# A change to a kernel

A Trainium2 kernel in Tile. Each change is traced through the code before it is run; then its result is given, and at the end why.

## The inputs

From the reference program:

~~~python
D_MODEL = 1024
BATCH = 1
SEQ = 512
DEPTH = 2
HEAD_DIM = 64
GRID_W = 64
BLOCK = 128
NA_HEADS = 8
NA_ROW_K = 8
NA_COL_K = 16
SW_Q_HEADS = 8
SW_KV_HEADS = 2
SW_WINDOW = 128
DIFF_HEADS = 4
N_BRANCH = 3
BRANCH_W = 512
D_FF = 2816
ROPE_THETA = 10000.0
EPS = 1e-6
NEG = -1e30
A_W = NA_HEADS * HEAD_DIM
B_QW = SW_Q_HEADS * HEAD_DIM
B_KVW = SW_KV_HEADS * HEAD_DIM
C_QKW = 2 * DIFF_HEADS * HEAD_DIM
C_VW = DIFF_HEADS * 2 * HEAD_DIM
SPLIT_SIZES = (A_W, A_W, A_W, B_QW, B_KVW, B_KVW, C_QKW, C_QKW, C_VW, N_BRANCH * D_MODEL)
IN_COLS = sum(SPLIT_SIZES)
DEPTH_2 = 1
N_META = 16
NEG_INF = -1e30
SWA_WINDOW = 128
SWA_Q_HEADS = 8
SWA_KV_HEADS = 2
SWA_GROUP = SWA_Q_HEADS // SWA_KV_HEADS
FOX_HEADS = 8
LRU_WIDTH = D_MODEL // 2
LRU_BLOCKS = 8
LRU_BLOCK_DIM = LRU_WIDTH // LRU_BLOCKS
CONV_WIDTH = 4
LRU_C = 8.0
REL_BUCKETS = 32
REL_MAX_DIST = 128
D_FF_2 = ((-(-8 * D_MODEL // 3)) + 255) // 256 * 256
IN_COLS_2 = sum(SPLIT_SIZES_2)
_drawn_inputs = setup_inputs
def setup_inputs(seed=0):
    out = dict(first_inputs(seed))
    for name, value in second_inputs(seed + 1).items():
        if name != "x":
            out[name + "_2"] = value
    return out
def setup_inputs(seed=0):
    import zlib
    import numpy as np
    out = dict(_drawn_inputs(seed))
    spreads = {}
    factors = {'sw_sink': 8.0,
     'rel_bias_table_2': 3.363,
     'norm_mix_2': 4.657,
     'swa_sinks_2': 200.0,
     'conv_b_2': 3.486,
     'lru_b_r_2': 32.579,
     'lru_b_i_2': 8.0,
     'norm_ffn_2': 7.299}
    for name, (base, spread) in spreads.items():
        noise = np.random.default_rng([zlib.crc32(name.encode()), seed]).standard_normal(out[name].shape)
        drawn = base * np.exp(spread * noise) if base else spread * noise
        out[name] = __import__('jax').numpy.asarray(drawn.astype(out[name].dtype))
    for name, factor in factors.items():
        out[name] = (out[name] * factor).astype(out[name].dtype)
    return out
~~~

## The kernel

This version passes the check below. Parts that the changes do not touch are left out, as marked.

~~~python
import math
from contextlib import ExitStack
import numpy as np
import concourse.bass as bass
import concourse.tile as tile
from concourse import mybir
from concourse.masks import make_identity
from concourse._compat import with_exitstack
F32 = mybir.dt.float32
F32R = mybir.dt.float32r
I32 = mybir.dt.int32
AF = mybir.ActivationFunctionType
ALU = mybir.AluOpType
PSUM = bass.MemoryType.PSUM
P = 128
D = 1024
KD = D // P
NX = 512
NM = 16
T = NX + NM
FF = 2816
NF = FF // P
FH = NF // 2
# ... lines 24 to 27 left out
FULL1 = [(NM, T)]
HALF1 = [(NM, 272), (272, T)]
HALF2 = [(0, 272), (272, T)]
BLK = [(0, 16), (16, 144), (144, 272), (272, 400), (400, 528)]
C_QA, C_KA, C_VA, C_QB, C_KB, C_VB, C_QC, C_KC, C_VC, C_GL = (
    0, 512, 1024, 1536, 2048, 2176, 2304, 2816, 3328, 3840)
E_QA, E_KA, E_VA, E_QF, E_KF, E_VF, E_FL, E_XC, E_YC, E_GL = (
# ... lines 35 to 66 left out
def net(ctx: ExitStack, tc: tile.TileContext, A: dict, out: bass.AP):
    nc = tc.nc
    V, S, G, TE = nc.vector, nc.scalar, nc.gpsimd, nc.tensor
    def cols(ap, a, b):
        return ap[:, a:b]
    cp = ctx.enter_context(tc.tile_pool(name="const", bufs=1))
    act = ctx.enter_context(tc.tile_pool(name="act", bufs=1))
    rp = ctx.enter_context(tc.tile_pool(name="raw", bufs=2))
    wp = ctx.enter_context(tc.tile_pool(name="wgt", bufs=3))
    tp = ctx.enter_context(tc.tile_pool(name="tmp", bufs=2))
# ... lines 77 to 79 left out
    pv_ = ctx.enter_context(tc.tile_pool(name="pv", bufs=1, space=PSUM))
    def mbank():
        return pm.tile([P, 512], F32, tag="m", name="m")
    def abank():
        return pa.tile([P, 512], F32, tag="a", name="a")
    def tbank():
        return pt.tile([P, 512], F32, tag="t", name="t")
    def obank():
        return pv_.tile([P, 512], F32, tag="o", name="o")
    ident = cp.tile([P, P], F32, name="ident")
    make_identity(nc, ident)
    ones = cp.tile([P, P], F32, name="ones")
# ... lines 92 to 101 left out
    def tq(tag, bufs=None):
        return tp.tile([P, 272], F32, tag=tag, name=tag, bufs=bufs)
# ... lines 104 to 108 left out
    braw = tp.tile([P, 512], F32, tag="big", name="braw", bufs=2)
# ... lines 110 to 125 left out
    for name, src in (
# ... lines 127 to 131 left out
        ("lru_b_i", A["lru_b_i_2"][0].rearrange("(c p) -> c p", p=P)),
        ("lam", A["lru_lambda_2"][0].rearrange("(c p) -> c p", p=P)),
    ):
        BI[name] = r
        r = rows(braw, r, src)
    nb = r
    for b in range(2, 4):
        nc.sync.dma_start(xt[b], A["x"][0, b * P:(b + 1) * P, :])
    gt = cp.tile([P, ng], F32, name="gt")
    bt = cp.tile([P, nb], F32, name="bt")
    for src, dst, n in ((graw, gt, ng), (braw, bt, nb)):
        ps = tbank()
        TE.transpose(ps[:, :n], src[:n, :P], ident[:n, :n])
        V.tensor_copy(dst, ps[:, :n])
# ... lines 146 to 148 left out
        V.tensor_scalar_mul(gh[:, o:o + 16], gt[:, GI[name]:GI[name] + 16], 0.5)
    bgh = cp.tile([P, 48], F32, name="bgh")
    V.tensor_scalar_mul(bgh, bt[:, BI["b_gate"]:BI["b_gate"] + 48], 0.5)
    def gain(name, l, m):
        return gt[:, GI[name] + 8 * l + m:GI[name] + 8 * l + m + 1]
# ... lines 154 to 174 stand in the diff
            col = r[:, c:c + 1]
            TE.matmul(ps[:, a:b], bass.AP(r.tensor, col.offset, [list(col.ap[0]), [0, P]]),
                      ident[:b - a, :b - a], start=True, stop=True)
        return ps[:, :chunks[-1][1]]
# ... lines 179 to 199 stand in the diff
            for j in range(2):
                for i in range(2):
                    m, b = 2 * m2 + j, (s[0] - NM) // P + i
                    TE.transpose(ps[:, (2 * j + i) * P:(2 * j + i + 1) * P], xt[b][:, m * P:(m + 1) * P], ident)
# ... lines 204 to 213 stand in the diff
    me_ = cp.tile([P, 256], F32, name="me_")
    ms_ = cp.tile([P, 384], F32, name="ms_")
    for dst, nm in ((cos, "c_cos"), (sin, "c_sin"), (mm_, "c_mm"), (me_, "c_me"), (ms_, "c_ms")):
        nc.sync.dma_start(dst, A[nm])
    lamt = cp.tile([P, 4], F32, name="lamt")
# ... lines 219 to 221 left out
    for l in range(2):
        nc.sync.dma_start(sinkn[:, 24 + 8 * l:32 + 8 * l], bcast(A["sw_sink"], 8 * l, 8))
    nc.sync.dma_start(sinkn[:, 40:48], bcast(A["swa_sinks_2"], 0, 8))
    V.tensor_scalar_mul(sinkn[:, 0:24], sinkn[:, 24:48], -1.0)
    subg = cp.tile([P, 2], F32, name="subg")
    for l in range(2):
        li = 0.8 - 0.6 * math.exp(-0.3 * l)
        lt = tp.tile([P, 512], F32, tag="big", name="lt", bufs=2)
        for j, nm in enumerate(("diff_lambda_q1", "diff_lambda_k1", "diff_lambda_q2", "diff_lambda_k2")):
            nc.sync.dma_start(lt[:, 64 * j:64 * j + 64], bcast(A[nm], 64 * l, 64))
        e = tp.tile([P, 2], F32, tag="le", name="le", bufs=1)
        for j in range(2):
            V.tensor_mul(lt[:, 128 * j:128 * j + 64], lt[:, 128 * j:128 * j + 64], lt[:, 128 * j + 64:128 * j + 128])
            V.tensor_reduce(e[:, j:j + 1], lt[:, 128 * j:128 * j + 64], axis=mybir.AxisListType.X, op=ALU.add)
# ... lines 236 to 239 left out
    def load(src):
        k, n = src.shape[0] // P, src.shape[1]
        raw = rp.tile([P, 2048], F32, tag="raw", name="raw")[:, :k * n].rearrange("p (k n) -> p k n", k=k)
        nc.sync.dma_start(raw, src.rearrange("(k p) n -> p k n", p=P))
        return raw
    def halve(hi, lo, raw):
        S.copy(hi, raw)
        V.tensor_sub(lo, raw, hi.bitcast(F32))
    def wtile(k, n=P, pool=None, tag="w", size=1024, bufs=None):
        pool = pool or wp
        return tuple(pool.tile([P, size], F32R, tag=tag + x, name=tag + x, bufs=bufs)[:, :k * n]
                     .rearrange("p (k n) -> p k n", k=k) for x in "hl")
    def split(raw, into=None):
        k, n = raw.shape[1:]
        out_ = []
        for hi, lo in into or [wtile(k, n)]:
            kk = hi.shape[1]
            halve(hi, lo, raw[:, len(out_):len(out_) + kk])
            out_ += [(hi[:, i], lo[:, i]) for i in range(kk)]
        return out_
    def spare(i, k):
        c = HALF1[1][0] + i * P
        return uh[:, :k, c:c + P], ul[:, :k, c:c + P]
    def uop(k, s):
        return uh[:, k, s[0]:s[1]], ul[:, k, s[0]:s[1]]
    def mm3(ps, w, x, ks, first=True, last=True):
        for i, k in enumerate(ks):
            hi, lo = w[i]
# ... lines 268 to 309 stand in the diff
                    for i, (k0, k1) in enumerate(kc):
                        r0 = (fh * FH + k0) * P
                        raw = load(cols(w_dn[r0:(fh * FH + k1) * P, :], ms[0] * P, (ms[1] + 1) * P))
                        for j, m in enumerate(ms):
                            into = spare(i, k1 - k0) if fh == 1 and m == 5 else wtile(k1 - k0, P, fp, "d", 768, 5)
                            W[m, k0] = split(raw[:, :, j * P:(j + 1) * P], [into])
                    groups = [(s, m) for m in ms for s in segs]
                    if fh == 1 and ms[0] == 4:
                        groups = [(s, 4) for s in segs]
                    if fh == 1 and ms[0] == 6:
                        groups = [(s, m) for s in halves for m in (6, 7, 5)]
                    for s, m in groups:
                        ps = mbank()[:, :s[1] - s[0]]
                        for k0, k1 in kc:
                            mm3(ps, W[m, k0], lambda k: (hh[:, k, s[0]:s[1]], hl[:, k, s[0]:s[1]]),
                                range(k0, k1), k0 == 0, k1 == FH)
                        (evac if fh else partial)(m, s, ps)
                        if fh == 1 and m == 5:
                            finish(s)
    def over_halves(s, halves):
        return [(i, hs) for i, hs in enumerate(halves) if hs[0] >= s[0] and hs[1] <= s[1]]
    def merge_unit(n, mp, w_in, gl0, w_br, br_rows, ops, segs, gbias, done):
        rg = load(cols(w_in, gl0 + n * D + mp * 256, gl0 + n * D + mp * 256 + 256))
        rbr = rp.tile([P, 2048], F32, tag="raw", name="rawb")[:, :1024].rearrange("p (k n) -> p k n", k=4)
# ... lines 334 to 341 left out
        for j in range(2):
            m = 2 * mp + j
            js = slice(j * P, (j + 1) * P)
            wg, wb = split(rg[:, :, js]), split(rbr[:, :, js])
            for s in segs:
                nn = s[1] - s[0]
                pg, pb = mbank()[:, :nn], mbank()[:, :nn]
                mm3(pg, wg, lambda k: uop(k, s), range(KD))
                mm3(pb, wb, lambda k: ops(k, s), range(4))
                t = tp.tile([P, 512], F32, tag="big", name="gt_", bufs=2)[:, :nn]
# ... lines 352 to 358 left out
    def out_proj(w_out, mh, ml, off, segs, halves, evac, finish):
# ... lines 360 to 366 left out
        W = {}
# ... lines 368 to 377 left out
        for s in halves:
            for m in (5, 6, 7, 3, 4):
                ps = mbank()[:, :s[1] - s[0]]
                mm3(ps, W[m], lambda k: op(k, s), range(KD))
                evac(m, s, ps)
            finish(s)
    def mix1(l, evac, finish):
        w_in = A["w_in"][l]
        with ExitStack() as st:
            mp_ = st.enter_context(tc.tile_pool(name="mix", bufs=1))
            tl = lambda nm, dt=F32: mp_.tile([P, NX], dt, name=nm, tag=nm)
            xq = [tl("xq%d" % i) for i in range(4)]
            xk = [tl("xk%d" % i) for i in range(4)]
            sq_ = [tl("sq%d" % i) for i in range(4)]
# ... lines 392 to 394 left out
            vs = mp_.tile([P, 4, P], F32, name="vs", tag="vs")
            def work(tag, bufs=3):
                return mp_.tile([P, 512], F32, tag=tag, name=tag, bufs=bufs)
            def wslot():
                return yslot("w", 0, 4)[:, :NX]
# ... lines 400 to 449 stand in the diff
                    hd = 2 * hp + e
                    pe = slice(64 * e, 64 * e + 64)
                    rt = yslot("rt", 4, 2)
                    rpb = A["na_rpb"]
                    for rr in range(8):
                        nc.sync.dma_start(
                            rt[16 * rr:16 * rr + 16, :249],
                            bass.AP(rpb.tensor, rpb.offset + PAD + (16 - l * 8 - hd) * RPB - 256 - (7 - rr) * 31,
# ... lines 458 to 460 left out
                    vm = bass.AP(rt.tensor, base.offset + 248, [list(base.ap[0]), [-16, 2], [-31, 8], [-1, 16]])
                    ve = bass.AP(rt.tensor, base.offset + 240, [list(base.ap[0]), [0, 2], [-31, 8], [-1, 16]])
                    v4 = lambda ap: ap.rearrange("p (j r c) -> p j r c", j=2, r=8)
                    G.tensor_sub(v4(bm[:, :256]), v4(mm_), vm)
                    G.tensor_sub(v4(bm[:, 256:512]), v4(me_), ve)
                    prs = [work("P", 4), work("P", 4)]
                    nm, sm = small("nm"), small("sm")
                    for g in range(4):
                        ps = abank()[:, :256]
                        kv = xk[hp][pe, :]
# ... lines 471 to 481 left out
                    for g2 in range(2):
# ... lines 483 to 491 left out
                        for i in range(2):
                            g = 2 * g2 + i
                            for c in range(2):
                                vt = (0, 3)[c] if g == 0 else g - 1 + c
                                TE.matmul(po[pe, g * P:(g + 1) * P], vn[:, vt, hd * 64:hd * 64 + 64],
                                          ptt[:, (2 * i + c) * P:(2 * i + c + 1) * P], start=c == 0, stop=c == 1)
                mid = lambda ap: ap.rearrange("p (r c) -> p r c", c=64)[:, :, 8:56].rearrange("p r (m i) -> p m r i", m=3)
                edge = lambda ap: ap.rearrange("p (r e i) -> p r e i", r=8, i=8)[:, :, 0::7, :]
                oh, ol = tl("xq%d" % hp, F32R), tl("xk%d" % hp, F32R)
                outs["a", hp] = oh, ol
                for pv, fv in ((po[:, P:].rearrange("p (m r i) -> p m r i", m=3, r=8), mid),
                               (po[:, :P].rearrange("p (r e i) -> p r e i", r=8, e=2), edge)):
                    S.copy(fv(oh), pv)
                    V.tensor_sub(fv(ol), pv, fv(oh.bitcast(F32)))
            def rope(ps, dst, by):
                a, b = wslot(), wslot()
                V.tensor_mul(a, ps, by)
                for q in range(4):
                    nc.sync.dma_start(b[32 * q:32 * q + 32, :], a[32 * (q ^ 1):32 * (q ^ 1) + 32, :])
                G.tensor_mul(b, b, sin)
                V.tensor_mul(a, a, cos)
                V.tensor_add(dst, a, b)
            for hp in range(4):
                na_pair(hp)
            for pr in range(2):
                raw = rp.tile([P, 2048], F32, tag="raw", name="raw").rearrange("p (k n) -> p k n", k=KD)
                for j in range(2):
                    for b in range(2):
# ... lines 520 to 527 stand in the diff
                    vt = wslot()
                    V.tensor_mul(vt, ps, rb[:, NM:])
                    to_tokens(vt, vs)
            project(load(cols(w_in, C_KB, C_KB + 256)), ev_kv)
            def sw_pair(jp):
                po = obank()
                for e in range(2):
                    hd = jp + 4 * e
                    pe = slice(64 * e, 64 * e + 64)
                    nm, sm = small("nm"), small("sm")
                    for n in range(4):
                        k0, k1 = max(0, n - 1), min(4, n + 2)
                        w = (k1 - k0) * P
                        ps = abank()[:, :w]
                        TE.matmul(ps, sq_[jp][pe, n * P:(n + 1) * P], sk[pe, k0 * P:k1 * P], start=True, stop=True)
# ... lines 543 to 545 left out
                        sink = sinkn[:, 8 * l + hd:8 * l + hd + 1]
                        V.tensor_copy(px[:, w:], sink)
                        V.tensor_tensor_reduce(out=pp, in0=ps, in1=ms_[:, mo:mo + w], scale=1.0, scalar=sink,
                                               op0=ALU.add, op1=ALU.min, accum_out=nm[:, n:n + 1])
# ... lines 550 to 553 left out
                        ps = tbank()
                        for c in range(k1 - k0):
                            TE.transpose(ps[:, c * P:(c + 1) * P], pp[:, c * P:(c + 1) * P], ident)
                        ptt = work("pt", 3)
                        S.copy(ptt[:, :w], ps[:, :w])
                        for c in range(k1 - k0):
                            TE.matmul(po[pe, n * P:(n + 1) * P], vs[:, k0 + c, 64 * e:64 * e + 64],
                                      ptt[:, c * P:(c + 1) * P], start=c == 0, stop=c == k1 - k0 - 1)
                oh, ol = tl("sq%d" % jp, F32R), tl("so%d" % jp, F32R)
                outs["b", jp] = oh, ol
                S.copy(oh, po)
                V.tensor_sub(ol, po, oh.bitcast(F32))
            for jp in range(4):
                sw_pair(jp)
            dq = [tl("dq%d" % i) for i in range(4)]
# ... lines 569 to 579 stand in the diff
                project(raw, ev)
            def diff_head(hd):
                po = obank()
                for n in range(4):
                    prs = [work("P", 4), work("P", 4)]
                    nm, sm = small("nm"), small("sm")
                    for t in range(2):
                        pe = slice(64 * t, 64 * t + 64)
                        ps = abank()
                        TE.matmul(ps, dq[hd][pe, n * P:(n + 1) * P], dk[hd][pe, :], start=True, stop=True)
# ... lines 590 to 595 left out
                    V.scalar_tensor_tensor(pr_, pr_, sm[:, 0:1], prs[1], ALU.mult, ALU.subtract)
                    ps = tbank()
                    for c in range(4):
                        TE.transpose(ps[:, c * P:(c + 1) * P], pr_[:, c * P:(c + 1) * P], ident)
                    ptt = work("pt", 3)
                    S.copy(ptt, ps)
                    for c in range(4):
                        TE.matmul(po[:, n * P:(n + 1) * P], vn[:, c, hd * P:(hd + 1) * P], ptt[:, c * P:(c + 1) * P],
                                  start=c == 0, stop=c == 3)
                dq[hd], dk[hd] = tl("dq%d" % hd), tl("dk%d" % hd)
                V.tensor_copy(dq[hd], po)
                S.activation(dk[hd], po, AF.Square)
            for hd in range(4):
# ... lines 609 to 615 stand in the diff
                outs["c", hd] = oh, ol
                S.copy(oh, rr)
                V.tensor_sub(ol, rr, oh.bitcast(F32))
            gb = lambda n, m: bgh[:, 24 * l + 8 * n + m:24 * l + 8 * n + m + 1]
            mk = lambda b: (lambda k, s: tuple(o[:, s[0] - NM:s[1] - NM] for o in outs[b, k]))
            for n, (ops, br, done) in enumerate(((mk("a"), None, "first"), (mk("b"), "gqa", ""), (mk("c"), None, ""))):
                for mp in range(4):
                    merge_unit(n, mp, w_in, C_GL, A["w_branch"][l, n], br, ops, FULL1, gb, done)
            mh = [tl("%s%d" % (t, i), F32R) for t in ("xq", "xk") for i in range(4)]
            ml = [tl("%s%d" % (t, i), F32R) for t in ("sq", "so") for i in range(4)]
            out_proj(A["w_out"][l], mh, ml, NM, FULL1, HALF1, evac, finish)
    def log_sigmoid(x, shape, tag):
# ... lines 628 to 631 left out
        S.activation(a, a, AF.Tanh, scale=1.0 / 16)
        V.tensor_scalar(b, a, -1.0, 1.0, ALU.mult, ALU.add)
# ... lines 634 to 636 left out
        for _ in range(3):
# ... lines 638 to 648 left out
        V.scalar_tensor_tensor(x, c, -2.0, a, ALU.mult, ALU.add)
    def mix2(evac, finish):
        w_in = A["w_in_2"][0]
        with ExitStack() as st:
            mp_ = st.enter_context(tc.tile_pool(name="mix2", bufs=1))
            tl = lambda nm, dt=F32: mp_.tile([P, T], dt, name=nm, tag=nm)
            outs = {}
            xc = [tl("xc%d" % i) for i in range(4)]
# ... lines 657 to 660 left out
            ak = tl("ak")
            vf = mp_.tile([P, 5, NX], F32, name="vf", tag="vf")
            va = mp_.tile([P, 5, P], F32, name="va", tag="va")
            def work(tag, bufs=3, n=T):
                return mp_.tile([P, n], F32, tag=tag, name=tag, bufs=bufs)
# ... lines 666 to 681 stand in the diff
                for b in range(4):
                    a0, a1 = BLK[b + 1]
                    TE.transpose(ps[:, b * P:(b + 1) * P], src[:, a0:a1], ident)
                V.tensor_copy(dst[:, 1:, :], ps.rearrange("p (b f) -> p b f", b=4))
                ps = tbank()
                TE.transpose(ps[:NM, :P], src[:, :NM], ident)
# ... lines 688 to 695 stand in the diff
            project(load(cols(w_in, E_FL, E_FL + 8)),
                    lambda j, ps, s: V.tensor_mul(cum[:8, s[0]:s[1]], ps, rb[:8, s[0]:s[1]]))
            V.tensor_scalar_add(cum[:8, :], cum[:8, :], fb[:8, 0:1])
            lsg = small("lsg", 4, 1)
            V.tensor_copy(lsg, bt[:, BI["lam"]:BI["lam"] + 4])
            log_sigmoid(lsg, (P, 4), "lsa")
            V.tensor_scalar_mul(lsg, lsg, -4.0)
            for c in range(4):
                x3 = yslot("l0", 0, 1)
                V.tensor_scalar(x3, xc[c], bias("conv_w", 12 + c), bias("conv_b", c), ALU.mult, ALU.add)
                for d in range(1, 4):
                    V.scalar_tensor_tensor(x3[:, d:], xc[c][:, :T - d], bias("conv_w", 4 * (3 - d) + c), x3[:, d:],
                                           ALU.mult, ALU.add)
                gates = []
                for nm_, wn, bn in ((1, "lru_w_r_2", "lru_b_r"), (2, "lru_w_i_2", "lru_b_i")):
                    bd = mp_.tile([P, P], F32, tag="bd", name="bd", bufs=1)
                    V.memset(bd, 0.0)
                    for e in range(2):
                        nc.sync.dma_start(bd[64 * e:64 * e + 64, 64 * e:64 * e + 64], A[wn][0, 2 * c + e])
                    g_ = yslot("l%d" % nm_, nm_, 1)
                    for s in HALF2:
# ... lines 717 to 720 left out
                rg, ig = gates
# ... lines 722 to 745 left out
            for pr in range(2):
# ... lines 747 to 751 left out
                def ev(j, ps, s):
                    if s[0] == 0:
                        vts[j] = yslot("vt", 4, 2)
                    V.tensor_mul(vts[j][:, s[0]:s[1]], ps, rb[:, s[0]:s[1]])
                    if s[1] == T:
                        to_tokens(vts[j], vf[:, :, (2 * pr + j) * P:(2 * pr + j + 1) * P])
                project(raw, ev)
            for pr in range(2):
                raw = rp.tile([P, 2048], F32, tag="raw", name="raw").rearrange("p (k n) -> p k n", k=KD)
# ... lines 761 to 767 left out
            def ev_kv(j, ps, s):
                if j == 0:
                    V.tensor_mul(ak[:, s[0]:s[1]], ps, rb[:, s[0]:s[1]])
                    return
                if s[0] == 0:
                    vts[0] = yslot("vt", 4, 2)
                V.tensor_mul(vts[0][:, s[0]:s[1]], ps, rb[:, s[0]:s[1]])
                if s[1] == T:
                    to_tokens(vts[0], va)
# ... lines 777 to 787 left out
            def fox_pair(hp):
                po = obank()
                o0 = small("o0", NM, 2)
                for e in range(2):
                    hd = 2 * hp + e
                    hs = slice(hd * 64, hd * 64 + 64)
# ... lines 794 to 801 left out
                    for n, (a0, a1) in enumerate(BLK):
# ... lines 803 to 807 left out
                        parts = [(0, a0, cb[:q, :a0]), (a0, a1, cd)] if n else [(0, a1, cd)]
# ... lines 809 to 815 left out
                        for i, (b0, b1, by) in enumerate(parts):
                            src = ps2[:, :P] if wide and i else ps[:q, b0:b1]
# ... lines 818 to 831 left out
                        ps, c0 = (tbank(), 0) if wide else (ps, n * P)
                        TE.transpose(ps[:NM, c0:c0 + q], pr_[:q, :NM], ident[:q, :q])
                        S.copy(ptt[:NM, :q], ps[:NM, c0:c0 + q])
                        dst = po[pe, a0 - NM:a1 - NM] if n else abank()[pe, :NM]
# ... lines 836 to 847 left out
            def swa_pair(jp):
                po = obank()
                o0 = small("o0", NM, 2)
                for e in range(2):
                    hd = jp + 4 * e
# ... lines 853 to 857 left out
                    for n, (a0, a1) in enumerate(BLK):
# ... lines 859 to 873 left out
                        dst = po[pe, a0 - NM:a1 - NM] if n else abank()[pe, :NM]
# ... lines 875 to 883 left out
                        for i, b in enumerate(blks):
                            kk = BLK[b][1] - BLK[b][0]
                            if n <= 1:
                                S.copy(ptt[:kk, i * P:i * P + q], ps[:kk, i * P:i * P + q])
                            TE.matmul(dst, va[:kk, b, 64 * e:64 * e + 64], ptt[:kk, i * P:i * P + q],
                                      start=i == 0, stop=i == len(blks) - 1)
                        if n == 0:
                            S.copy(o0[pe, :], dst)
                oh, ol = tl("aq%d" % jp, F32R), ao[:, jp, :]
                outs["a", jp] = oh, ol
                for pv, a0, a1 in ((o0, 0, NM), (po, NM, T)):
                    S.copy(oh[:, a0:a1], pv)
                    V.tensor_sub(ol[:, a0:a1], pv, oh[:, a0:a1].bitcast(F32))
# ... lines 897 to 899 left out
            mk = lambda b: (lambda k, s: tuple(o[:, s[0]:s[1]] for o in outs[b, k]))
            for n, ops, br, done in ((2, mk("c"), None, "first"), (1, mk("b"), None, ""), (0, mk("a"), "gqa", "")):
                for mp in range(4):
                    merge_unit(n, mp, w_in, E_GL, A["w_branch_2"][0, n], br, ops, HALF2, lambda n, m: 0.0, done)
            mh = [tl("%s%d" % (t, i), F32R) for t in ("xc", "yc") for i in range(4)]
# ... lines 905 to 915 stand in the diff
        def evac(m, s, ps):
            if add:
                V.tensor_add(y[:, m, s[0]:s[1]], ps, y[:, m, s[0]:s[1]])
            else:
                V.tensor_copy(y[:, m, s[0]:s[1]], ps)
            note(y, m, s, HALF1)
        return evac
    def finish_y(gpost, gpre, meta=False):
# ... lines 924 to 930 stand in the diff
                G.tensor_add(h[:, m, a:b], h[:, m, a:b], u[:, :b - a])
# ... lines 932 to 964 stand in the diff
                V.scalar_tensor_tensor(ot, banks[c, m4], r[:, c:c + 1], yflat[:, 512 * m4:512 * m4 + 512],
                                       ALU.mult, ALU.mult)
                c0 = t0 - NM + c * P
                nc.sync.dma_start(out[0, c0:c0 + P, 512 * m4:512 * m4 + 512], ot)
    gn = lambda name, l=0: (lambda m: gain(name, l, m))
    ghalf = lambda name, l: (lambda m: gh[:, GH[name] + 8 * l + m:GH[name] + 8 * l + m + 1])
    for l in range(2):
        ffn(A["ffn1_w_gu"][l], A["ffn1_w_down"][l], FULL1, HALF1, part_y, evac_y(True),
            finish_y(ghalf("ffn1_post_g", l), gn("mix_pre_g", l)))
        mix1(l, evac_y(False), finish_y(gn("mix_post_g", l), gn("ffn2_pre_g", l)))
        if l == 1:
            mt = tp.tile([P, 512], F32, tag="big", name="mt", bufs=2)
            for i in range(2):
                nc.sync.dma_start(mt[32 * i:32 * i + NM, :], A["meta_tokens_2"][:, 512 * i:512 * i + 512])
            for m in range(KD):
                ps = tbank()
                p0 = 32 * (m // 4)
                TE.transpose(ps[:, :NM], mt[p0:p0 + NM, m % 4 * P:(m % 4 + 1) * P], ident[p0:p0 + NM, p0:p0 + NM])
                V.tensor_copy(h[:, m, :NM], ps[:, :NM])
        nxt = gn("norm_mix_2") if l else gn("ffn1_pre_g", 1)
        ffn(A["ffn2_w_gu"][l], A["ffn2_w_down"][l], FULL1, HALF1, part_y, evac_y(True),
# ... lines 986 to 994 stand in the diff
    "w_out", "mix_post_g", "ffn2_pre_g", "ffn2_w_gu", "ffn2_w_down", "ffn2_post_g", "meta_tokens_2",
    "rel_bias_table_2", "norm_mix_2", "w_in_2", "swa_sinks_2", "fox_forget_bias_2", "conv_w_2", "conv_b_2",
    "lru_w_r_2", "lru_b_r_2", "lru_w_i_2", "lru_b_i_2", "lru_lambda_2", "w_branch_2", "w_out_2", "norm_ffn_2",
    "w_ffn_in_2", "w_ffn_out_2", "norm_final_2",
]
def kernel(**inputs):
# ... lines 1001 to 1004 left out
    data = {n: np.ascontiguousarray(inputs[n]) for n in _INS}
# ... lines 1006 to 1011 left out
    o = nc.dram_tensor("out_0_dram", (1, NX, D), F32, kind="ExternalOutput").ap()
# ... lines 1013 to 1016 left out
~~~

## The check

Each version is built for the chip and then run in the instruction-level simulator with its race detector on. The run must end, and the outputs must be finite and agree with the reference within bounds. A version can fail by a data race, a semaphore race, a deadlock, NaN or inf, wrong values, a read of memory that it has not written, or a refusal by the build. The simulator fills memory that was never written with NaN and refuses most reads of bytes that still belong to an earlier tile. Tile gives a tile its slot at its first write; tiles of one tag take their slots in the order in which the code first writes them, while other ready work may be reordered; a deadlock over slots is found when the kernel is built.

## Change 1, to the kernel above

~~~diff
--- before.py
+++ after.py
@@ -154,21 +154,22 @@
     def bias(name, i):
         return bt[:, BI[name] + i:BI[name] + i + 1]
     rb = act.tile([P, T], F32, name="rb")
-    def rs_small(acc, chunks, n):
+    def add_up(ps, sq, chunks, first, last):
+        for c, (a, b) in enumerate(chunks):
+            TE.matmul(ps[:b - a, c:c + 1], sq[:, a:b], ones[:, 0:1], start=first and c == 0,
+                      stop=last and c == len(chunks) - 1)
+    def rs_small(ps, chunks, n):
         cn, nc_ = chunks[0][1] - chunks[0][0], len(chunks)
-        ps = abank()
-        for c, (a, b) in enumerate(chunks):
-            TE.matmul(ps[:cn, c:c + 1], acc[:, a:b], ones[:, 0:1], start=True, stop=True)
         t4 = tp.tile([P, 16], F32, tag="rs", name="rs", bufs=2)
         v, w, r, q = (t4[:cn, 4 * i:4 * i + nc_] for i in range(4))
         V.tensor_scalar(v, ps[:cn, :nc_], 1.0 / n, EPS, ALU.mult, ALU.add)
-        V.tensor_scalar_mul(w, v, -0.5)
         V.tensor_scalar(r.bitcast(I32), v.bitcast(I32), 1, None, ALU.arith_shift_right)
         V.tensor_scalar(r.bitcast(I32), r.bitcast(I32), -1.0, float(0x5F3759DF), ALU.mult, ALU.add)
-        for _ in range(3):
-            V.tensor_mul(q, r, r)
-            V.tensor_mul(q, q, w)
-            V.scalar_tensor_tensor(r, q, 1.5, r, ALU.add, ALU.mult)
+        V.tensor_mul(q, r, r)
+        V.tensor_mul(q, q, v)
+        V.tensor_scalar(w, q, 0.375, -1.25, ALU.mult, ALU.add)
+        V.tensor_mul(w, w, q)
+        V.scalar_tensor_tensor(r, w, 1.875, r, ALU.add, ALU.mult)
         return r
     def spread(r, chunks, ps):
         for c, (a, b) in enumerate(chunks):
@@ -179,21 +180,23 @@
     def chunked(n):
         k = 2 if n == 256 else 4
         return [(i * n // k, (i + 1) * n // k) for i in range(k)]
-    def sumsq(src, acc, first):
+    def sumsq(src, ps, first, last, chunks=None):
         n = src.shape[-1]
-        if first:
-            S.activation(acc[:, :n], src, AF.Square)
-        else:
-            sq = tq("sq", 2)
-            S.activation(sq[:, :n], src, AF.Square)
-            V.tensor_add(acc[:, :n], acc[:, :n], sq[:, :n])
+        sq = tq("sq", 3)
+        S.activation(sq[:, :n], src, AF.Square)
+        add_up(ps, sq, chunks or chunked(n), first, last)
     def enter(m, a, b, g, src=None):
         src = h[:, m, a:b] if src is None else src
         S.activation(uh[:, m, a:b], src, AF.Copy, scale=g)
         V.scalar_tensor_tensor(ul[:, m, a:b], src, g, uh[:, m, a:b].bitcast(F32), ALU.mult, ALU.subtract)
-    def set_rb(s, acc):
+    def set_rb(s, ps):
         ch = chunked(s[1] - s[0])
-        S.copy(rb[:, s[0]:s[1]], spread(rs_small(acc, ch, D), ch, tbank()))
+        S.copy(rb[:, s[0]:s[1]], spread(rs_small(ps, ch, D), ch, tbank()))
+    later = []
+    def flush():
+        for f in later:
+            f()
+        later.clear()
     for s in HALF1:
         for m2 in range(KD // 2):
             ps = tbank()
@@ -204,10 +207,10 @@
             for j in range(2):
                 enter(2 * m2 + j, s[0], s[1], gain("ffn1_pre_g", 0, 2 * m2 + j), ps[:, 256 * j:256 * j + 256])
             V.tensor_copy(h[:, 2 * m2:2 * m2 + 2, s[0]:s[1]], ps.rearrange("p (j t) -> p j t", j=2))
-        acc = tq("accn", 2)
+        hs = abank()
         for m in range(KD):
-            sumsq(h[:, m, s[0]:s[1]], acc, m == 0)
-        set_rb(s, acc)
+            sumsq(h[:, m, s[0]:s[1]], hs, m == 0, m == KD - 1)
+        set_rb(s, hs)
     cos = cp.tile([P, NX], F32, name="cos")
     sin = cp.tile([P, NX], F32, name="sin")
     mm_ = cp.tile([P, 256], F32, name="mm_")
@@ -268,42 +271,66 @@
             xh, xl = x(k)
             for j, (a, b) in enumerate(((hi, xh), (hi, xl), (lo, xh))):
                 TE.matmul(ps, a, b, start=first and i == 0 and j == 0, stop=last and i == len(ks) - 1 and j == 2)
+    def lead(ws, segs, halves):
+        flush()
+        if segs == halves:
+            parts = [[mbank()[:, :s[1] - s[0]] for s in halves[:1]] for w in ws]
+            for p, w in zip(parts, ws):
+                p.append((obank() if p is parts[-1] else mbank())[:, :halves[1][1] - halves[1][0]])
+            out_ = [list(zip(segs, p)) for p in parts]
+        else:
+            banks = [mbank() for w in ws]
+            parts = [[b[:, s[0] - segs[0][0]:s[1] - segs[0][0]] for s in halves] for b in banks]
+            out_ = [[(segs[0], b)] for b in banks]
+        for w, p in zip(ws, parts):
+            mm3(p[0], w, lambda k: uop(k, halves[0]), range(KD))
+        for k in range(KD):
+            for w, p in zip(ws, parts):
+                mm3(p[1], w[k:k + 1], lambda k: uop(k, halves[1]), [k], k == 0, k == KD - 1)
+        return out_
     def ffn(w_gu, w_dn, segs, halves, partial, evac, finish):
         with ExitStack() as st:
             fp = st.enter_context(tc.tile_pool(name="ffn", bufs=1))
             hh = fp.tile([P, FH, T], F32R, name="hh")
             hl = fp.tile([P, FH, T], F32R, name="hl")
-            unit = 0
+            raws = {}
+            def weights(i):
+                f, up = divmod(i, 2)
+                if f not in raws:
+                    n = 1 if f == FH - 1 else 2 if f < FH - 1 else 1 + (f < NF - 1)
+                    for g in range(2):
+                        raw = load(cols(w_gu, g * FF + f * P, g * FF + (f + n) * P))
+                        for j in range(n):
+                            raws.setdefault(f + j, []).append(raw[:, :, j * P:(j + 1) * P])
+                into = None
+                if i in (3, 4):
+                    f_ = 7 + 2 * (i - 3)
+                    into = [tuple(x[:, f_:f_ + 2, :].rearrange("p f t -> p (f t)")[:, :KD * P]
+                                  .rearrange("p (k n) -> p k n", k=KD) for x in (hh, hl))]
+                return split(raws[f][up], into)
+            nl = 3 if segs != halves else 2
+            pre = lead([weights(i) for i in range(nl)], segs, halves)
+            def product(i, s, bank):
+                if i < nl:
+                    return dict(pre[i])[s]
+                ps = bank()[:, :s[1] - s[0]]
+                mm3(ps, W[i % 2], lambda k: uop(k, s), range(KD))
+                return ps
             for fh in range(2):
-                for f0 in range(0, FH, 2):
-                    nf = min(2, FH - f0)
-                    c0 = (fh * FH + f0) * P
-                    rg = load(cols(w_gu, c0, c0 + nf * P))
-                    ru = load(cols(w_gu, FF + c0, FF + c0 + nf * P))
-                    for j in range(nf):
-                        f = f0 + j
-                        js = slice(j * P, (j + 1) * P)
-                        W = []
-                        for raw in (rg, ru):
-                            into = None
-                            if unit in (3, 4):
-                                f_ = 7 + 2 * (unit - 3)
-                                into = [tuple(x[:, f_:f_ + 2, :].rearrange("p f t -> p (f t)")[:, :KD * P]
-                                              .rearrange("p (k n) -> p k n", k=KD) for x in (hh, hl))]
-                            unit += 1
-                            W.append(split(raw[:, :, js], into))
-                        for s in (halves if fh == 0 and f < 4 else segs):
-                            n = s[1] - s[0]
-                            pg, pu = mbank()[:, :n], mbank()[:, :n]
-                            mm3(pg, W[0], lambda k: uop(k, s), range(KD))
-                            mm3(pu, W[1], lambda k: uop(k, s), range(KD))
-                            sg = tp.tile([P, 512], F32, tag="big", name="sg", bufs=2)[:, :n]
-                            rs = rb[:, s[0]:s[1]]
-                            V.tensor_mul(sg, pg, rs)
-                            S.activation(sg, sg, AF.Silu)
-                            G.tensor_mul(sg, sg, rs)
-                            V.tensor_mul(sg, sg, pu)
-                            halve(hh[:, f, s[0]:s[1]], hl[:, f, s[0]:s[1]], sg)
+                for f in range(FH):
+                    i = 2 * (fh * FH + f)
+                    W = [None if i + u < nl else weights(i + u) for u in range(2)]
+                    for s in segs:
+                        n = s[1] - s[0]
+                        pg = product(i, s, mbank)
+                        pu = product(i + 1, s, obank if i + 1 == nl else mbank)
+                        sg = tp.tile([P, 512], F32, tag="big", name="sg", bufs=2)[:, :n]
+                        rs = rb[:, s[0]:s[1]]
+                        V.tensor_mul(sg, pg, rs)
+                        S.activation(sg, sg, AF.Silu)
+                        G.tensor_mul(sg, sg, rs)
+                        V.tensor_mul(sg, sg, pu)
+                        halve(hh[:, f, s[0]:s[1]], hl[:, f, s[0]:s[1]], sg)
                 kc = [(0, 6), (6, FH)]
                 W = {}
                 for ms in ([0, 1], [2, 3], [4, 5], [6, 7]):
@@ -400,50 +427,49 @@
             def small(tag, n=4, bufs=4):
                 return mp_.tile([P, n], F32, tag=tag, name=tag, bufs=bufs)
             rbq = mp_.tile([P, NX], F32, name="rbq")
-            for a, b in HALF1:
-                S.mul(rbq[:, a - NM:b - NM], rb[:, a:b], -0.125)
             early = []
             for i in (0, 2):
                 early.append([tuple(tl("%s%d" % (t, i + j), F32R).rearrange("p (k n) -> p k n", k=4)
                                     for t in ("dq", "dk")) for j in range(2)])
-            units = [0]
-            def project(raw, evac_, halves=None):
+            raws = [load(cols(w_in, c, c + 256)) for c in (C_QA, C_KA)]
+            tiles = [raw[:, :, j * P:(j + 1) * P] for raw in raws for j in range(2)]
+            pre = [p[0][1] for p in lead([split(x) for x in tiles[:3]], FULL1, HALF1)]
+            for a, b in HALF1:
+                S.mul(rbq[:, a - NM:b - NM], rb[:, a:b], -0.125)
+            def project(raw, evac_, at=9, done=()):
                 for j in range(raw.shape[2] // P):
-                    u = units[0]
-                    units[0] += 1
-                    w = split(raw[:, :, j * P:(j + 1) * P], early[u - 3] if u in (3, 4) else None)
-                    for s in (halves or FULL1):
-                        ps = mbank()[:, :s[1] - s[0]]
-                        mm3(ps, w, lambda k: uop(k, s), range(KD))
-                        evac_(j, ps, (s[0] - NM) // 64, (s[1] - NM) // 64)
-            def na_q(dst, ps, r0, r1):
+                    ps = done[j] if j < len(done) else None
+                    if ps is None:
+                        ps = mbank()
+                        w = split(raw[:, :, j * P:(j + 1) * P], early[at + j] if at + j < 2 and at + j >= 0 else None)
+                        mm3(ps, w, lambda k: uop(k, FULL1[0]), range(KD))
+                    evac_(j, ps)
+            def na_q(dst, ps):
                 pv = ps.rearrange("p (r c) -> p r c", c=64)
-                rv = rbq[:, 64 * r0:64 * r1].rearrange("p (r c) -> p r c", c=64)
+                rv = rbq.rearrange("p (r c) -> p r c", c=64)
                 mid = lambda x: x[:, :, 8:56].rearrange("p r (m i) -> p r m i", m=3)
                 edge = lambda x: x.rearrange("p r (e i) -> p r e i", i=8)[:, :, 0::7, :]
-                V.tensor_mul(dst[:, P:].rearrange("p (m r i) -> p r m i", m=3, r=8)[:, r0:r1], mid(pv), mid(rv))
-                V.tensor_mul(dst[:, :P].rearrange("p (r e i) -> p r e i", r=8, e=2)[:, r0:r1], edge(pv), edge(rv))
-            def na_k(dst, ps, r0, r1):
+                V.tensor_mul(dst[:, P:].rearrange("p (m r i) -> p r m i", m=3, r=8), mid(pv), mid(rv))
+                V.tensor_mul(dst[:, :P].rearrange("p (r e i) -> p r e i", r=8, e=2), edge(pv), edge(rv))
+            def na_k(dst, ps):
                 fv = lambda x: x.rearrange("p (r j c) -> p r j c", j=4, c=16)
-                V.tensor_mul(dst.rearrange("p (j r c) -> p r j c", j=4, r=8)[:, r0:r1], fv(ps),
-                             fv(rb[:, NM + 64 * r0:NM + 64 * r1]))
+                V.tensor_mul(dst.rearrange("p (j r c) -> p r j c", j=4, r=8), fv(ps), fv(rb[:, NM:]))
             def to_tokens(src, dst):
                 ps = tbank()
                 for b in range(4):
                     TE.transpose(ps[:, b * P:(b + 1) * P], src[:, b * P:(b + 1) * P], ident)
                 V.tensor_copy(dst, ps.rearrange("p (b f) -> p b f", b=4))
             for pr in range(2):
-                hv = HALF1 if pr == 0 else None
-                raw = load(cols(w_in, C_QA + pr * 256, C_QA + pr * 256 + 256))
-                project(raw, lambda j, ps, r0, r1: na_q(xq[2 * pr + j], ps, r0, r1), hv)
-                raw = load(cols(w_in, C_KA + pr * 256, C_KA + pr * 256 + 256))
-                project(raw, lambda j, ps, r0, r1: na_k(xk[2 * pr + j], ps, r0, r1), hv)
+                raw = raws[0] if pr == 0 else load(cols(w_in, C_QA + pr * 256, C_QA + pr * 256 + 256))
+                project(raw, lambda j, ps: na_q(xq[2 * pr + j], ps), 9, () if pr else pre[:2])
+                raw = raws[1] if pr == 0 else load(cols(w_in, C_KA + pr * 256, C_KA + pr * 256 + 256))
+                project(raw, lambda j, ps: na_k(xk[2 * pr + j], ps), 9 if pr else -1, () if pr else pre[2:])
                 raw = load(cols(w_in, C_VA + pr * 256, C_VA + pr * 256 + 256))
-                def ev(j, ps, r0, r1):
+                def ev(j, ps):
                     vt = wslot()
-                    na_k(vt, ps, r0, r1)
+                    na_k(vt, ps)
                     to_tokens(vt, vn[:, :, (2 * pr + j) * P:(2 * pr + j + 1) * P])
-                project(raw, ev)
+                project(raw, ev, 9 if pr else 1)
             def na_pair(hp):
                 po = obank()
                 for e in range(2):
@@ -520,8 +546,8 @@
                         c = C_QB + 256 * b + 64 * (2 * pr + j)
                         nc.sync.dma_start(raw[:, :, P * j + 64 * b:P * j + 64 * b + 64],
                                           cols(w_in, c, c + 64).rearrange("(k p) n -> p k n", p=P))
-                project(raw, lambda j, ps, r0, r1: rope(ps, sq_[2 * pr + j], rbq))
-            def ev_kv(j, ps, r0, r1):
+                project(raw, lambda j, ps: rope(ps, sq_[2 * pr + j], rbq))
+            def ev_kv(j, ps):
                 if j == 0:
                     rope(ps, sk, rb[:, NM:])
                 else:
@@ -569,11 +595,11 @@
             dk = [tl("dk%d" % i) for i in range(4)]
             for pr in range(2):
                 raw = load(cols(w_in, C_QC + pr * 256, C_QC + pr * 256 + 256))
-                project(raw, lambda j, ps, r0, r1: rope(ps, dq[2 * pr + j], rbq))
+                project(raw, lambda j, ps: rope(ps, dq[2 * pr + j], rbq))
                 raw = load(cols(w_in, C_KC + pr * 256, C_KC + pr * 256 + 256))
-                project(raw, lambda j, ps, r0, r1: rope(ps, dk[2 * pr + j], rb[:, NM:]))
+                project(raw, lambda j, ps: rope(ps, dk[2 * pr + j], rb[:, NM:]))
                 raw = load(cols(w_in, C_VC + pr * 256, C_VC + pr * 256 + 256))
-                def ev(j, ps, r0, r1):
+                def ev(j, ps):
                     vt = wslot()
                     V.tensor_mul(vt, ps, rb[:, NM:])
                     to_tokens(vt, vn[:, :, (2 * pr + j) * P:(2 * pr + j + 1) * P])
@@ -609,7 +635,9 @@
                 diff_head(hd)
             for hd in range(4):
                 ch = [(P * i, P * i + P) for i in range(4)]
-                ps = spread(rs_small(dk[hd], ch, P), ch, abank())
+                ps = abank()
+                add_up(ps, dk[hd], ch, True, True)
+                ps = spread(rs_small(ps, ch, P), ch, tbank())
                 rr = work("pt", 3)
                 V.scalar_tensor_tensor(rr, dq[hd], subg[:, l:l + 1], ps, ALU.mult, ALU.mult)
                 oh, ol = tl("dq%d" % hd, F32R), tl("dk%d" % hd, F32R)
@@ -666,16 +694,21 @@
             def small(tag, n=2, bufs=4):
                 return mp_.tile([P, n], F32, tag=tag, name=tag, bufs=bufs)
             rbq = tl("rbq")
+            raw = load(cols(w_in, E_XC, E_XC + 256))
+            pre = lead([split(raw[:, :, j * P:(j + 1) * P]) for j in range(2)], HALF2, HALF2)
             for a, b in HALF2:
                 S.mul(rbq[:, a:b], rb[:, a:b], -0.125)
-            def project(raw, evac_):
+            def project(raw, evac_, done=None):
                 n_ = raw.shape[2]
                 for j0 in range(0, n_, P):
-                    w = split(raw[:, :, j0:min(j0 + P, n_)])
                     mw = min(P, n_ - j0)
+                    w = None if done else split(raw[:, :, j0:min(j0 + P, n_)])
                     for s in HALF2:
-                        ps = mbank()[:mw, :s[1] - s[0]]
-                        mm3(ps, w, lambda k: uop(k, s), range(KD))
+                        if done:
+                            ps = dict(done[j0 // P])[s]
+                        else:
+                            ps = mbank()[:mw, :s[1] - s[0]]
+                            mm3(ps, w, lambda k: uop(k, s), range(KD))
                         evac_(j0 // P, ps, s)
             def to_tokens(src, dst):
                 ps = tbank()
@@ -688,8 +721,10 @@
                 V.tensor_copy(dst[:NM, 0, :], ps[:NM, :P])
             for nm_, dst, c in (("xc", xc, E_XC), ("yc", yc, E_YC)):
                 for pr in range(2):
-                    raw = load(cols(w_in, c + pr * 256, c + pr * 256 + 256))
-                    project(raw, lambda j, ps, s: V.tensor_mul(dst[2 * pr + j][:, s[0]:s[1]], ps, rb[:, s[0]:s[1]]))
+                    head = pr == 0 and dst is xc
+                    raw = raw if head else load(cols(w_in, c + pr * 256, c + pr * 256 + 256))
+                    project(raw, lambda j, ps, s: V.tensor_mul(dst[2 * pr + j][:, s[0]:s[1]], ps, rb[:, s[0]:s[1]]),
+                            pre if head else None)
             fb = small("fb", 1, 1)
             nc.sync.dma_start(fb[:8], A["fox_forget_bias_2"].rearrange("l h -> h l"))
             cum = tl("cum")
@@ -905,11 +940,13 @@
             ml = [tl("%s%d" % (t, i), F32R) for t in ("fq", "fk") for i in range(4)]
             out_proj(A["w_out_2"][0], mh, ml, 0, HALF2, HALF2, evac, finish)
     ac = {}
-    def note(x, m, s, halves):
+    def note(x, m, s, halves, chunks=None):
         for i, (a, b) in over_halves(s, halves):
             if m == 0:
-                ac[i] = tq("acc%d" % i, 1)
-            sumsq(x[:, m, a:b], ac[i], m == 0)
+                ac[i] = abank(), []
+            ps, seen = ac[i]
+            seen.append(m)
+            sumsq(x[:, m, a:b], ps, len(seen) == 1, len(seen) == KD, chunks and chunks((a, b)))
     def part_y(m, s, ps):
         S.copy(y[:, m, s[0]:s[1]], ps)
     def evac_y(add):
@@ -924,7 +961,7 @@
         def finish(s):
             a, b = s
             ch = chunked(b - a)
-            ps = spread(rs_small(ac[HALF1.index(s)], ch, D), ch, tbank())
+            ps = spread(rs_small(ac[HALF1.index(s)][0], ch, D), ch, tbank())
             for m in range(KD):
                 u = tq("u", 2)
                 V.scalar_tensor_tensor(u[:, :b - a], y[:, m, a:b], gpost(m), ps, ALU.mult, ALU.mult)
@@ -932,33 +969,37 @@
                 enter(m, a, b, gpre(m))
             if meta and a == NM:
                 a = 0
-            acc = tq("accn", 2)
+            hs = abank()
             for m in range(KD):
-                sumsq(h[:, m, a:b], acc, m == 0)
-            set_rb((a, b), acc)
+                sumsq(h[:, m, a:b], hs, m == 0, m == KD - 1)
+            later.append(lambda: set_rb((a, b), hs))
         return finish
     def part_h(m, s, ps):
         V.tensor_add(h[:, m, s[0]:s[1]], ps, h[:, m, s[0]:s[1]])
-    def evac_h(m, s, ps):
-        part_h(m, s, ps)
-        note(h, m, s, HALF2)
+    def evac_h(chunks=None):
+        def evac(m, s, ps):
+            part_h(m, s, ps)
+            note(h, m, s, HALF2, chunks)
+        return evac
+    def blocks(s):
+        t0 = max(s[0], NM) - s[0]
+        return [(t0, t0 + P), (t0 + P, t0 + 2 * P)]
     def finish_h(g):
         def finish(s):
             for m in range(KD):
                 enter(m, s[0], s[1], g(m))
-            set_rb(s, ac[HALF2.index(s)])
+            ps = ac[HALF2.index(s)][0]
+            later.append(lambda: set_rb(s, ps))
         return finish
     def finish_out(s):
         t0 = max(s[0], NM)
-        ch = [(t0 - s[0], t0 - s[0] + P), (t0 - s[0] + P, t0 - s[0] + 2 * P)]
         banks = {}
-        for m4 in range(2):
-            for c in range(2):
-                banks[c, m4] = ((abank, tbank), (tbank, obank))[c][m4]()
-                for j in range(4):
-                    TE.transpose(banks[c, m4][:, j * P:(j + 1) * P],
-                                 h[:, 4 * m4 + j, t0 + c * P:t0 + (c + 1) * P], ident)
-        r = rs_small(ac[HALF2.index(s)], ch, D)
+        for c, m4, bank in ((0, 0, tbank), (0, 1, tbank), (1, 0, obank), (1, 1, abank)):
+            if bank is abank:
+                r = rs_small(ac[HALF2.index(s)][0], blocks(s), D)
+            banks[c, m4] = bank()
+            for j in range(4):
+                TE.transpose(banks[c, m4][:, j * P:(j + 1) * P], h[:, 4 * m4 + j, t0 + c * P:t0 + (c + 1) * P], ident)
         for c in range(2):
             for m4 in range(2):
                 ot = tp.tile([P, 512], F32, tag="big", name="ot", bufs=2)
@@ -986,9 +1027,9 @@
             finish_y(ghalf("ffn2_post_g", l), nxt, l == 1))
     for m in range(KD):
         enter(m, 0, NM, gain("norm_mix_2", 0, m))
-    mix2(evac_h, finish_h(gn("norm_ffn_2")))
+    mix2(evac_h(), finish_h(gn("norm_ffn_2")))
     nc.sync.dma_start(yflat[:, :D], bcast(A["norm_final_2"], 0, D))
-    ffn(A["w_ffn_in_2"][0], A["w_ffn_out_2"][0], HALF2, HALF2, part_h, evac_h, finish_out)
+    ffn(A["w_ffn_in_2"][0], A["w_ffn_out_2"][0], HALF2, HALF2, part_h, evac_h(blocks), finish_out)
 _INS = [
     "x", "ffn1_pre_g", "ffn1_w_gu", "ffn1_w_down", "ffn1_post_g", "mix_pre_g", "w_in", "na_rpb", "sw_sink",
     "diff_lambda_q1", "diff_lambda_k1", "diff_lambda_q2", "diff_lambda_k2", "diff_subln_g", "w_branch", "b_gate",
~~~

### Trace

1. The diff, hunk by hunk.
- `add_up`, `rs_small`: column sums move into PSUM matmuls; three Newton steps become one polynomial step on `v, w, r, q`.
- `sumsq`, `set_rb`, `later`/`flush`: tag "sq" gets 3 bufs; sums go to an `abank()`; `rb` writes are deferred.
- Prologue: `hs = abank()` replaces tag "accn".
- `lead`, `ffn`: the first 2 or 3 weight tiles are multiplied ahead into tags "m" and "o"; `weights(i)` loads tag "raw" and splits into "wh"/"wl".
- `mix1`: `lead` on three tiles, `rbq` moved after it, `project` gets `at` and `done`; the lambdas lose `r0, r1`; the diff-head norm uses `add_up` and `tbank()`.
- `mix2`: `lead` on the first `xc` load.
- `note`, `finish_y`, `finish_h`, `finish_out`: `ac[i]` is an "a" bank; `evac_h(chunks)`; the output banks are reordered.

2. Do the groups in `add_up` destroy each other? `start=first and c == 0` is set on one matmul per bank. The Trainium skill, PSUM — Partial Sum Buffer, states that this flag clears the written-bits of the whole bank on the quadrants written, and that later groups on disjoint columns then overwrite first and add afterwards. With n=256 the chunks are 2 × 128 partitions. With n=272 they are 4 × 68 partitions, all from partition 0. At m=0, column 0 clears and columns 1.. overwrite; m=1..7 add. Each `hs` or `ac[i]` is its own bank, so `start=first and c == 0` closes this.

3. Does `note` start and stop correctly out of order? `if m == 0:` makes the bank, and m=0 is the first group in `ffn`. The order for fh=1 is 0,1,2,3,4,6,7,5, so `len(seen) == KD` falls on m=5, just before `finish(s)`. In `out_proj` the handling of m=0..2 is left out; the printed tail is (5,6,7,3,4).

4. What accuracy does the new `rs_small` give? With q = v·r² and e = q−1, the factor is 1.875 − 1.25q + 0.375q² = 1 − e/2 + 3e²/8. The exact q^(−1/2) is 1 − e/2 + 3e²/8 − 5e³/16 + ….
- The seed from `0x5F3759DF` is off by up to about 3.4%, so e ranges from about −0.068 to +0.069.
- The remainder is 0.3125 × 0.068³ ≈ 1.0e-4 at the extremes, and about 2e-5 for e = 0.04.
- The removed loop maps δ to 1.5δ²: 3.4e-2 → 1.75e-3 → 4.6e-6 → below fp32 rounding.

The relative error of r therefore rises from about 1e-7 to as much as 1e-4 per token, with one sign across all 1024 features.

5. Where does r go?
- `finish_out` multiplies the output by `r[:, c:c + 1]`, so up to 1e-4 relative error lands directly on whole output rows.
- `rb` scales q and k, so attention logits carry twice the error. `norm_mix_2` is scaled by 4.657, which enlarges the logits by about 21.7.
- In the last `ffn`, `rs` enters twice, under `norm_ffn_2` × 7.299.

The kernel pays three matmuls per product in `mm3` (hi·hi, hi·lo, lo·hi) and builds `log_sigmoid` by its own iteration. That points to bounds near fp32 level. The bound itself is not printed. A value fault is likely here, provided nothing earlier stops the run.

6. Is `rb` read before the deferred write? `finish_y` and `finish_h` append to `later`. Every following `ffn`, `mix1` or `mix2` calls `lead`, whose first line is `flush()`. `rbq` is computed after `lead`, and `rs = rb[...]` is read after `pre`. The closures bind `a, b, hs` per call of `finish`. With `meta`, `a = 0` gives (0, 272), matching `chunked(272)`.

7. Can tag "a" lock up while `hs` waits for `flush`? The pool sizes (lines 77 to 79) are left out. The old `finish_out` held two `tbank()` tiles at once, and the old `ffn` held `pg, pu`.
- In `ffn` the live tiles are `ac[0]` and `ac[1]`. `finish(s0)` reads `ac[0]`, then `hs0` takes its slot. `finish(s1)` reads `ac[1]`, then `hs1` takes that slot. `flush` frees both.
- In `finish_out(s0)` the `abank` tile comes after `rs_small(ac[0])`, while `ac[1]` is still live. That makes two tiles.

The peak is 2, and each release depends only on earlier code. The `if bank is abank:` placement provides the slot.

8. Tag "m" in `lead`.
- FULL1 holds three "m" banks. `pu = product(3, s, obank)` takes "o", because `i + 1 == nl`. At f=2, `pg` reuses a bank that the f=0 products free.
- HALF2 holds three "m" banks and one "o".
- In `mix1` the `na_q` and `na_k` reads of `pre` are written before the fourth `mbank()`.

This needs 3 bufs. Eight banks less a=2, t=2 and o=1 leaves 3, which fits.

9. Two halves share one bank in `lead`. All `p[0]` groups (columns 0:256) end before any `p[1]` group starts. The later start flag clears bits only, so the data of the first half survives. No matmul returns to `p[0]`.

10. Tags "raw" (2 bufs) and "wh"/"wl" (3 bufs).
- `weights(0)` loads gate and up for f=0,1. Splits 0, 1, 2 take three slots.
- `i in (3, 4)` goes into `hh[:, 7:9]` and `hh[:, 9:11]`. 1056 ≥ 1024 columns, and both are read before f=7 and f=9 write them.
- Split 3 frees the up raw tile. The gate raw tile was freed by split 2.
- In `mix1`, `at=-1, j=1` gives `early[0]`, `at=1, j=0` gives `early[1]`, and `at + j = 2` falls back to `wtile`. `pre[2:]` has length 1.

11. Load indices. f=10 gives n=1. f=11,13,…,19 give n=2. f=21 gives `1 + (21 < 21)` = 1. The last columns are 2816 + 22·128 = 5632, inside `w_gu`. `W[i % 2]` picks the gate for even i and the up tile for odd i. For nl=3, f=1 gives W = [None, weights(3)], and `product(2)` returns from `pre`.

12. Shapes in the final stage. `blocks((0,272))` gives (16,144), (144,272). `blocks((272,528))` gives (0,128), (128,256). These match the chunks passed through `evac_h(blocks)`. In the diff head, `add_up` writes four columns on 128 partitions, `dk[hd]` is F32, and each Vector instruction takes one PSUM input.

13. Weighing. The accumulation flags, slot counts, deferred `rb` and indices all close on printed lines. A slot deadlock remains possible only through pool sizes that are left out. The fault present on every schedule is the single polynomial step. It leaves up to 1e-4 relative error in every norm, directly in the output scale and amplified through the logits. The forecast is finite values outside the bounds, with a pass possible if the bounds are looser than the three-matmul design suggests.

Verdict before the run: it gives wrong values (chance of passing: 36 in 100).

### Result

The version passed the check.

## Why change 1 passed

A near version read memory that it had not written, or went out of bounds:

~~~text
RuntimeError: Attempt to read data for psum tensor a_30327 (id: 1401) accessed memory that's potentially conflicting with
  - a_23927 (line 84, id: 1176)
~~~

From that version to this one:

~~~diff
--- before.py
+++ after.py
@@ -181,9 +181,9 @@
         k = 2 if n == 256 else 4
         return [(i * n // k, (i + 1) * n // k) for i in range(k)]
-    def sumsq(src, ps, first, last):
+    def sumsq(src, ps, first, last, chunks=None):
         n = src.shape[-1]
         sq = tq("sq", 3)
         S.activation(sq[:, :n], src, AF.Square)
-        add_up(ps, sq, chunked(n), first, last)
+        add_up(ps, sq, chunks or chunked(n), first, last)
     def enter(m, a, b, g, src=None):
         src = h[:, m, a:b] if src is None else src
@@ -941,5 +941,5 @@
             out_proj(A["w_out_2"][0], mh, ml, 0, HALF2, HALF2, evac, finish)
     ac = {}
-    def note(x, m, s, halves):
+    def note(x, m, s, halves, chunks=None):
         for i, (a, b) in over_halves(s, halves):
             if m == 0:
@@ -947,5 +947,5 @@
             ps, seen = ac[i]
             seen.append(m)
-            sumsq(x[:, m, a:b], ps, len(seen) == 1, len(seen) == KD)
+            sumsq(x[:, m, a:b], ps, len(seen) == 1, len(seen) == KD, chunks and chunks((a, b)))
     def part_y(m, s, ps):
         S.copy(y[:, m, s[0]:s[1]], ps)
@@ -977,7 +977,12 @@
     def part_h(m, s, ps):
         V.tensor_add(h[:, m, s[0]:s[1]], ps, h[:, m, s[0]:s[1]])
-    def evac_h(m, s, ps):
-        part_h(m, s, ps)
-        note(h, m, s, HALF2)
+    def evac_h(chunks=None):
+        def evac(m, s, ps):
+            part_h(m, s, ps)
+            note(h, m, s, HALF2, chunks)
+        return evac
+    def blocks(s):
+        t0 = max(s[0], NM) - s[0]
+        return [(t0, t0 + P), (t0 + P, t0 + 2 * P)]
     def finish_h(g):
         def finish(s):
@@ -989,13 +994,11 @@
     def finish_out(s):
         t0 = max(s[0], NM)
-        ch = [(t0 - s[0], t0 - s[0] + P), (t0 - s[0] + P, t0 - s[0] + 2 * P)]
         banks = {}
-        for m4 in range(2):
-            for c in range(2):
-                banks[c, m4] = ((abank, tbank), (tbank, obank))[c][m4]()
-                for j in range(4):
-                    TE.transpose(banks[c, m4][:, j * P:(j + 1) * P],
-                                 h[:, 4 * m4 + j, t0 + c * P:t0 + (c + 1) * P], ident)
-        r = rs_small(ac[HALF2.index(s)][0], ch, D)
+        for c, m4, bank in ((0, 0, tbank), (0, 1, tbank), (1, 0, obank), (1, 1, abank)):
+            if bank is abank:
+                r = rs_small(ac[HALF2.index(s)][0], blocks(s), D)
+            banks[c, m4] = bank()
+            for j in range(4):
+                TE.transpose(banks[c, m4][:, j * P:(j + 1) * P], h[:, 4 * m4 + j, t0 + c * P:t0 + (c + 1) * P], ident)
         for c in range(2):
             for m4 in range(2):
@@ -1025,7 +1028,7 @@
     for m in range(KD):
         enter(m, 0, NM, gain("norm_mix_2", 0, m))
-    mix2(evac_h, finish_h(gn("norm_ffn_2")))
+    mix2(evac_h(), finish_h(gn("norm_ffn_2")))
     nc.sync.dma_start(yflat[:, :D], bcast(A["norm_final_2"], 0, D))
-    ffn(A["w_ffn_in_2"][0], A["w_ffn_out_2"][0], HALF2, HALF2, part_h, evac_h, finish_out)
+    ffn(A["w_ffn_in_2"][0], A["w_ffn_out_2"][0], HALF2, HALF2, part_h, evac_h(blocks), finish_out)
 _INS = [
     "x", "ffn1_pre_g", "ffn1_w_gu", "ffn1_w_down", "ffn1_post_g", "mix_pre_g", "w_in", "na_rpb", "sw_sink",
~~~

The weakest place is the handover of the sums in the last `ffn`. `add_up` writes `ps[:b - a, c:c + 1]` and `rs_small` reads `ps[:cn, :nc_]`, so both must use the same chunk list. This rule comes from the code; the refusal of a stale read is the simulator's.

In the near version `sumsq` always used `chunked(n)`. For the first half, n=272 gives 4 columns on 68 partitions. `finish_out` read with `ch`, which is 2 columns on 128 partitions. Partitions 68 to 127 were never written under that tile. The message fits: a read of `a_30327` meets bytes of `a_23927`. The first is likely `ac[0]`, the second likely an earlier `abank()` tile of `mix2`. The message does not name the reading instruction.

Here `evac_h(blocks)` passes `chunks and chunks((a, b))` down to `chunks or chunked(n)`, and the reader takes `blocks(s)`. Writer and reader both use (16,144), (144,272), then (0,128), (128,256).

The Trainium skill, PSUM — Partial Sum Buffer, states that unwritten bytes keep their old data and stay readable. On a chip the near version would likely give wrong row scales with no error (not run).

The single polynomial step in `rs_small` leaves up to about 1e-4 relative error, and the run shows this to be within the bounds.

The trace in hindsight. Step 5 went wrong at "That points to bounds near fp32 level." The bound is not printed; it was inferred from the three matmuls of `mm3` and the iteration in `log_sigmoid`. Step 13 then ranked this guess as "The fault present on every schedule". The numbers of step 4 recount correctly (0.3125 × 0.068³ ≈ 1.0e-4), but they give an error size, not a violation.

The printed code tempers the amplification. The error is one scale per token, and `finish_y` renormalises `y` before `G.tensor_add(h[:, m, a:b], ...)`, so much of an `rb` error likely cancels in the first two layers. The scales in `finish_y` and `finish_out` carry the error themselves, and `part_h` adds to `h` with no such renormalisation. With no structural fault found, the printed lines gave no ground for a failure beyond the guessed bound.

Step 12 closed the real risk correctly. Step 7's "The `if bank is abank:` placement provides the slot" is overstated: the near version took `abank` first and still built with no deadlock over slots; its run stopped at the refused read.

To carry over. When sums move into a PSUM bank with one column per chunk, check that every reader uses the chunk list of the writer, in partitions and in columns. A cheaper iteration with a small bounded error is no ground for forecasting wrong values when the bound is not printed.
